# A change to a kernel

A Trainium2 kernel in raw Bass. Each change is traced through the code before it is run; then its result is given, and at the end why.

## The inputs

From the reference program:

~~~python
D_MODEL = 1024
BATCH = 1
SEQ = 256
DEPTH = 1
A_HEADS = 8
A_HEAD_DIM = 64
IDX_HEADS = 8
IDX_DIM = 32
TOPK_MAX = 256
Q_BLOCK = 128
REL_BUCKETS = 32
REL_MAX_DIST = 128
B_HEADS = 4
B_KEY_DIM = 128
B_VAL_DIM = 128
CHUNK = 64
N_EXPERTS = 32
TOP_K = 4
D_FF = 1024
SWIGLU_LIMIT = 7.0
SWIGLU_ALPHA = 1.702
EXPERT_BLOCK = 256
EPS = 1e-6
A_WIDTH = A_HEADS * A_HEAD_DIM
B_WIDTH = B_HEADS * B_VAL_DIM
IN_SPLITS = (A_WIDTH, A_WIDTH, A_WIDTH,
             IDX_HEADS * IDX_DIM, IDX_HEADS, IDX_DIM,
             B_HEADS * B_KEY_DIM, B_HEADS * B_KEY_DIM,
             B_WIDTH, B_WIDTH,
             D_MODEL, D_MODEL)
IN_WIDTH = sum(IN_SPLITS)
kernel_name = "hybrid_dsa_hgrn2_moe_block"
_drawn_inputs = setup_inputs
def setup_inputs(seed: int = 0) -> dict:
    key = jax.random.key(seed)
    ks = jax.random.split(key, 18)
    nrm = jax.random.normal
    f32 = jnp.float32
    return {
        "x": nrm(ks[0], (BATCH, SEQ, D_MODEL), f32),
        "w_in": nrm(ks[1], (DEPTH, D_MODEL, IN_WIDTH), f32) * D_MODEL ** -0.5,
        "w_up_a": nrm(ks[2], (DEPTH, A_WIDTH, D_MODEL), f32) * A_WIDTH ** -0.5,
        "w_up_b": nrm(ks[3], (DEPTH, B_WIDTH, D_MODEL), f32) * B_WIDTH ** -0.5,
        "w_out": nrm(ks[4], (DEPTH, D_MODEL, D_MODEL), f32) * D_MODEL ** -0.5,
        "norm_mix": 1.0 + 0.1 * nrm(ks[5], (DEPTH, D_MODEL), f32),
        "norm_ffn": 1.0 + 0.1 * nrm(ks[6], (DEPTH, D_MODEL), f32),
        "norm_final": 1.0 + 0.1 * nrm(ks[7], (D_MODEL,), f32),
        "hgrn_norm": 1.0 + 0.1 * nrm(ks[8], (DEPTH, B_HEADS, B_VAL_DIM), f32),
        "lb_logits": 0.5 * nrm(ks[9], (DEPTH + 1, B_HEADS * B_KEY_DIM), f32),
        "rel_bias": 0.5 * nrm(ks[10], (REL_BUCKETS, A_HEADS), f32),
        "w_router": nrm(ks[11], (DEPTH, D_MODEL, N_EXPERTS), f32) * D_MODEL ** -0.5,
        "b_router": 0.01 * nrm(ks[12], (DEPTH, N_EXPERTS), f32),
        "w_gu": nrm(ks[13], (DEPTH, N_EXPERTS, D_MODEL, 2 * D_FF), f32) * D_MODEL ** -0.5,
        "b_gu": 0.01 * nrm(ks[14], (DEPTH, N_EXPERTS, 2 * D_FF), f32),
        "w_down": nrm(ks[15], (DEPTH, N_EXPERTS, D_FF, D_MODEL), f32) * D_FF ** -0.5,
        "b_down": 0.01 * nrm(ks[16], (DEPTH, N_EXPERTS, D_MODEL), f32),
    }
def setup_inputs(seed=0):
    import zlib
    import numpy as np
    out = dict(_drawn_inputs(seed))
    spreads = {}
    factors = {'b_gu': 8.0, 'b_down': 8.0}
    for name, (base, spread) in spreads.items():
        noise = np.random.default_rng([zlib.crc32(name.encode()), seed]).standard_normal(out[name].shape)
        drawn = base * np.exp(spread * noise) if base else spread * noise
        out[name] = __import__('jax').numpy.asarray(drawn.astype(out[name].dtype))
    for name, factor in factors.items():
        out[name] = (out[name] * factor).astype(out[name].dtype)
    return out
~~~

## The kernel

This version passes the check below. Parts that the changes do not touch are left out, as marked.

~~~python
import math
from contextlib import ExitStack
import numpy as np
import concourse.bass as bass
from concourse import mybir
F32 = mybir.dt.float32
F32R = mybir.dt.float32r
I32 = mybir.dt.int32
U32 = mybir.dt.uint32
ALU = mybir.AluOpType
ACT = mybir.ActivationFunctionType
AX = mybir.AxisListType
P = 128
D, S = 1024, 256
NT = S // P
NJ = D // P
AH, AD = 8, 64
IH, ID = 8, 32
TOPK = min(256, S // 4)
BH, BD = 4, 128
NE, TOP_K, FF = 32, 4, 1024
BUCKETS, MAX_DIST = 32, 128
EPS = 1e-6
LIMIT, ALPHA = 7.0, 1.702
SLOTS = 64
# ... lines 26 to 32 left out
IN_COLS = {"iq": 1536, "aq": 0, "ak": 512, "av": 1024, "bq": 1832, "bf": 2344, "bi": 2856,
           "bg": 3368, "ga0": 3880, "ga1": 4392, "gb0": 4904, "gb1": 5416}
ORDER = ["iq", "aq", "ak", "av", "bq", "bf", "bi", "bg", "ga0", "ga1", "gb0", "gb1"]
# ... lines 36 to 38 left out
CHUNK = 4096
HALF = CHUNK // 2
N_PRE = len(ORDER) + 4
RAW = 3
SPLIT = 6
UP_A, UP_B, OUT0, OUT1 = range(len(ORDER), N_PRE)
# ... lines 45 to 70 left out
def shape_constants():
    i = np.arange(P)
    cols = np.full((P, 1), -0.5, np.float32)
    consts = np.concatenate([
        np.eye(P), i[:, None] < i[None, :], np.ones((P, P)),
        np.where(i[None, :] <= i[:, None], 0.0, NONCAUSAL),
        np.broadcast_to(np.arange(S + SLOTS), (P, S + SLOTS)), cols,
# ... lines 78 to 88 left out
def build(nc, x, w_in, w_up_a, w_up_b, w_out, norm_mix, norm_ffn, norm_final, hgrn_norm, lb_logits,
          rel_bias, w_router, b_router, w_gu, b_gu, w_down, b_down, consts, levels, onehot, out):
    ctx = ExitStack()
    with ctx:
        def sb(name, words, dt=F32, parts=P):
            return ctx.enter_context(nc.sbuf_tensor(name, [parts, words], dt))
        def sem(name):
            return ctx.enter_context(nc.semaphore(name))
# ... lines 97 to 122 left out
        qk_region, silu_g = qk_silu[:, 0:3072], qk_silu[:, 3072:CHUNK]
# ... lines 124 to 130 left out
        psum = ctx.enter_context(nc.psum_tensor("psum", [P, 8, 512], F32))
        rel_rows = nc.dram_tensor("rel_rows", (AH, SHIFTS, PITCH + 1), F32)
        def banks(a, b):
            return psum[:, a:b, :].rearrange("p b n -> p (b n)")
        ident, before, ones, noncausal = (cst[:, i * P:(i + 1) * P] for i in range(4))
# ... lines 136 to 151 left out
        crossT = qk_region[:, 1024:1536].rearrange("p (h t) -> p h t", h=BH)
# ... lines 153 to 158 left out
        hq, hk, hf, hprod = (hg[:, i * 1024:(i + 1) * 1024] for i in range(4))
        y_b_high, y_b_low = hg_r[:, 0:1024], hg_r[:, 1024:2048]
# ... lines 161 to 185 left out
        minus_half = take(1)
        lb0, lb1, lbm, lb, lb_rest = (take(BH) for _ in range(5))
        tiny_lb = tiny[:, at[0] - 5 * BH:at[0] - 3 * BH]
        g_hgrn = take(BH)
# ... lines 190 to 192 left out
        o_ss, o_rs = take(NT * BH), take(NT * BH)
# ... lines 194 to 233 left out
        y_a_low_ready, y_b_high_ready, y_b_low_ready = (
            sem("y_a_low_ready"), sem("y_b_high_ready"), sem("y_b_low_ready"))
        evacuated = [sem("evacuated0"), sem("evacuated1")]
        rel_done, rel_row_ready = sem("rel_done"), sem("rel_row_ready")
        sig_ready = sem("sig_ready")
        score_mm, relu_ready, masks_ready, bias_ready = (
            sem("score_mm"), sem("relu_ready"), sem("masks_ready"), sem("bias_ready"))
        logits_mm, logits_ready, max_ready, exp_ready, probs_ready = (
            sem("logits_mm"), sem("logits_ready"), sem("max_ready"), sem("exp_ready"), sem("probs_ready"))
        probsT_mm, probsT_ready, ya_mm, ya_ready = (
            sem("probsT_mm"), sem("probsT_ready"), sem("ya_mm"), sem("ya_ready"))
# ... lines 245 to 253 stand in the diff
        ffn_gain_in, gu_bias_in, down_bias_in, final_gain_in = (
            sem(n) for n in ("ffn_gain_in", "gu_bias_in", "down_bias_in", "final_gain_in"))
        h2T_ready, h2T_ready_act = sem("h2T_ready"), sem("h2T_ready_act")
        h2_ready, h2T_mm, router_mm, router_max, router_exp, sel_ready, pos_mm = (
            sem(n) for n in ("h2_ready", "h2T_mm", "router_mm", "router_max",
                             "router_exp", "sel_ready", "pos_mm"))
        table_ready, last_trip_ready = sem("table_ready"), sem("last_trip_ready")
        h2_ready_act, wr_ready, pick0_ready = sem("h2_ready_act"), sem("wr_ready"), sem("pick0_ready")
# ... lines 262 to 299 left out
        def _(sp):
            for r in range(NT):
                sp.dma_start(xr[:, r, :], x[0, r * P:(r + 1) * P, :]).then_inc(x_in[r], 16)
            for n in range(SPLIT):
                s = slot_of(n)
                if n == RAW:
                    sp.wait_ge(rel_row_ready, 1)
                    sp.dma_start(rel_rows.ap(), rel_row.unsqueeze(1).broadcast_to([AH, SHIFTS, PITCH + 1])).then_inc(
# ... lines 308 to 322 left out
                c0 = IN_COLS[ORDER[n]]
                w = IDX_W if n == 0 else 512
                sp.dma_start(slot_in(n), w_in_v[:, :, c0:c0 + w]).then_inc(w_loaded[s], 16)
            for n in range(SPLIT, OUT0):
                s = slot_of(n)
                for half in range(2):
# ... lines 329 to 332 left out
                    if n < len(ORDER):
                        c0, j0 = IN_COLS[ORDER[n]], 4 * half
# ... lines 335 to 342 left out
                        sp.wait_ge(w_used[RAW - 1], turn_of(SPLIT - 1))
                        sp.dma_start(slot4(slot_of(OUT0 + c)), out_v[:, 4 * c:4 * c + 4, :]).then_inc(
                            w_loaded[slot_of(OUT0 + c)], 16)
            def load_chunk(e, p, c):
                src = gu_v[bass.ds(e, 1), :, 2 * c:2 * c + 2, :].rearrange("e p j n -> (e p) j n")
                sp.dma_start(homes[GU_HOME[p][c]].rearrange("p (j n) -> p j n", j=2), src).then_inc(gu_loaded[p][c // 2], 16)
            def load_pair(e, p, n):
                src = gu_v[bass.ds(e, 1), :, 4 * n:4 * n + 4, :].rearrange("e p j n -> (e p) (j n)")
                sp.dma_start(gu_pair[p][n], src).then_inc(gu_loaded[p][n], 16)
# ... lines 352 to 358 stand in the diff
            load_chunk(0, 0, 3)
            sp.wait_ge(merge_mm, NJ // 2)
            load_chunk(0, 0, 1)
            load_down(1, 1, 0)
            sp.wait_ge(merged_low_ready, NJ // 2)
            load_chunk(1, 1, 0)
            sp.wait_ge(w_used[slot_of(OUT0)], turn_of(SPLIT - 1) + 1)
            load_chunk(0, 0, 2)
# ... lines 367 to 453 left out
        def _(pe):
            mm = nc.tensor.matmul
            def transposes(src, bank0, done):
                for r in range(NT):
# ... lines 458 to 460 left out
                    dst = banks(bank0 + 2 * r, bank0 + 2 * r + 2).rearrange("p (j t) -> p j t", j=NJ)
# ... lines 462 to 469 left out
            def half_T(n, half):
                (high, low), b = split_parts(n, IN_FORM), 2 * (n % 2) + half
                for c in range(2):
                    dst = psum[:, b, c * S:(c + 1) * S]
                    cols = slice((2 * half + c) * P, (2 * half + c + 1) * P)
# ... lines 475 to 482 left out
            def half_tok(n, half):
                (high, low), b = split_parts(n, IN_FORM), 2 * (n % 2) + half
                rows = slice(half * P, (half + 1) * P)
                for j in range(NJ):
                    mm(psum[:, b, :], hT_high[:, j, rows], high[:, j, :], start=(j == 0), stop=False)
                    mm(psum[:, b, :], hT_low[:, j, rows], high[:, j, :], start=False, stop=False)
                if half == 0:
                    low_part(n)
                for j in range(NJ):
                    last = mm(psum[:, b, :], hT_high[:, j, rows], low[:, j, :], start=False, stop=(j == NJ - 1))
                return last
            def rows_T(n, half, amid=None):
                high, low = split_parts(n, IN_FORM)
                rows = range(4 * half, 4 * half + 4)
                dst = [psum[:, 2 * (n % 2) + c // 2, (c % 2) * S:(c % 2 + 1) * S] for c in range(4)]
                for c in range(4):
                    cols = slice(c * P, (c + 1) * P)
                    for j in rows:
                        mm(dst[c], high[:, j, cols], hT_high[:, j, :], start=(j == 0 and c % 2 == 0), stop=False,
                           skip_group_check=True)
                        mm(dst[c], high[:, j, cols], hT_low[:, j, :], start=False, stop=False, skip_group_check=True)
                    if c == 0 and amid:
                        amid()
                low_part(n, half)
                for c in range(4):
                    cols = slice(c * P, (c + 1) * P)
                    for j in rows:
# ... lines 510 to 516 stand in the diff
                    toks, dst = slice(r * P, (r + 1) * P), psum[:, 2 * (n % 2) + r, :]
# ... lines 518 to 523 stand in the diff
                    for j in rows:
                        last = mm(dst, hT_high[:, j, toks], low[:, j, :], start=False, stop=(j == NJ - 1),
                                  skip_group_check=True)
                return last
            def project(n, half, amid=None):
                if half == 0 or n >= SPLIT:
                    pe.wait_ge(high_ready, parts_before(n) + half + 1)
                if half == 0 and n >= 2:
                    pe.wait_ge(evacuated[n % 2], n // 2)
                if n < SPLIT:
                    last = half_tok(n, half) if ORDER[n] == "av" else half_T(n, half)
# ... lines 535 to 541 stand in the diff
                mm(psum[:, 7, :], idx_region[:, 512:640], idx_region[:, 512:1024], start=True, stop=True)
            pe.wait_ge(ident_in, 16)
            transposes(lambda r: (xn_ready, r + 1), 0, xT_done)
            pe.wait_ge(rel_in, 32)
            mm(psum[0:AH, 7, 0:PITCH + 1], rel_sb, oh_dist, start=True, stop=True).then_inc(rel_done, 1)
            pe.wait_ge(hT_ready, NT)
            pe.wait_ge(w_loaded[slot_of(0)], 16)
            w0 = slot_in(0)
            for m in range(2):
# ... lines 551 to 560 left out
            def scores(r):
                keys = (r + 1) * P
                for m in range(2):
                    for g in range(4):
                        rows = slice(g * ID, (g + 1) * ID)
                        last = mm(psum[:, 4 + g, m * keys:(m + 1) * keys], iqT[rows, m, r * P:(r + 1) * P],
                                  ik4[rows, 0:keys], start=True, stop=True)
                last.then_inc(score_mm, 1)
            def logits(r):
                keys = (r + 1) * P
                for m in range(4):
                    for a in range(2):
                        rows = slice(a * AD, (a + 1) * AD)
                        dst = banks(4, 8)[:, (4 * a + m) * keys:(4 * a + m + 1) * keys]
                        last = mm(dst, qT[rows, m, r * P:(r + 1) * P], kT[rows, m, 0:keys], start=True, stop=True)
                last.then_inc(logits_mm, 1)
            def probs_T(rnd):
                dst = banks(4, 6).rearrange("p (g q) -> p g q", q=P)
# ... lines 579 to 583 left out
            def values():
                dst = banks(4, 6).rearrange("p (m q) -> p m q", m=4)
                for h in range(AH):
                    rows = slice((h % 2) * AD, (h % 2 + 1) * AD)
                    cols = slice(h * AD, (h + 1) * AD)
                    at = 4 * (h % 2) + h // 2
                    mm(dst[rows, h // 2, :], v_a[:, 0, cols], pT0[:, at, :], start=True, stop=False)
                    last = mm(dst[rows, h // 2, P:S], v_a[:, 1, cols], pT1[:, at, :], start=False, stop=True)
                last.then_inc(ya_mm, 1)
            def diagonal():
                pe.wait_ge(hgrn_ready, 1)
                dst = banks(6, 8).rearrange("p (g t) -> p g t", t=P)
                for g in range(BH * NT):
                    for n in range(4):
                        block, cols = slice(32 * n, 32 * n + 32), slice(g * P + 32 * n, g * P + 32 * n + 32)
                        last = mm(dst[block, g, block], hk[:, cols], hq[:, cols], start=True, stop=True)
                last.then_inc(diag_mm, 1)
            def level(l):
                pe.wait_ge(level_ready, l + 1)
                dst = psum[:, 6 + l % 2, :]
                if l == LEVELS - 2:
                    for g in range(BH * NT):
                        for n in range(2):
                            at = g * P + 64 * n
                            last = mm(dst[64 * n:64 * n + 32, g * 64 + 32 * n:g * 64 + 32 * n + 32], hk[:, at:at + 32],
                                      hq[:, at + 32:at + 64], start=True, stop=True)
                elif l < LEVELS - 2:
                    for g in range(BH * NT):
                        for n in range(4):
                            cols = slice(g * P + 32 * n, g * P + 32 * n + 32)
                            odd = hq[:, cols].rearrange("p (n a l) -> p a n l", a=2, l=1 << l)[:, 1]
                            last = mm(dst[32 * n:32 * n + 32, g * 64 + 16 * n:g * 64 + 16 * n + 16], hk[:, cols], odd,
                                      start=True, stop=True)
                elif l < LEVELS:
                    for g in range(BH * NT):
                        odd = hq[:, g * P:(g + 1) * P].rearrange("p (n a l) -> p a n l", a=2, l=1 << l)[:, 1]
                        keys = P if l < LEVELS - 1 else P // 2
                        last = mm(dst[0:keys, g * 64:(g + 1) * 64], hk[:, g * P:g * P + keys], odd, start=True, stop=True)
                else:
                    for h in range(BH):
                        last = mm(dst[:, h * P:(h + 1) * P], hk[:, h * S:h * S + P], hq[:, h * S + P:(h + 1) * S],
# ... lines 625 to 651 left out
            project(7, 0, amid=diagonal)
# ... lines 653 to 681 left out
            for h in range(BH):
                cols = slice(h * P, (h + 1) * P)
# ... lines 684 to 686 left out
            last.then_inc(o_mm, 1)
            project(11, 1)
            def up(n, m, y_high, y_low):
                high, low = split_parts(n, UP_FORM)
                dst = psum[:, m // 2, (m % 2) * S:(m % 2 + 1) * S]
                cols = slice(m * P, (m + 1) * P)
                tok = [slice(k * S, (k + 1) * S) for k in range(4)]
# ... lines 694 to 699 left out
            pe.wait_ge(o_normed, 1)
            ob = hq.rearrange("p (r h e) -> p r h e", r=NT, h=BH)
            dst = banks(6, 8).rearrange("p (h t) -> p h t", h=BH)
            for h in range(BH):
                for r in range(NT):
                    last = nc.tensor.transpose(dst[:, h, r * P:(r + 1) * P], ob[:, r, h, :], ident)
            last.then_inc(yb_mm, 1)
            pe.wait_ge(ya_ready, 1)
            pe.wait_ge(y_a_low_ready, 1)
            pe.wait_ge(high_ready, parts_before(UP_A) + 2)
            low_part(UP_A, 1)
            pe.wait_ge(evacuated[0], len(ORDER) // 2)
            for m in range(NJ):
                if m == NJ // 2:
                    pe.wait_ge(evacuated[1], len(ORDER) // 2)
                last = up(UP_A, m, y_a_high, y_a_low)
# ... lines 716 to 722 stand in the diff
            halves = [(r, half) for r in range(NT) for half in range(2)]
            def residual():
                pe.wait_ge(x_parts_ready, 3)
                for r, half in halves:
                    cols = slice(r * D + half * 512, r * D + (half + 1) * 512)
                    mm(psum[:, 4 + 2 * r + half, :], ident_r, x_high[:, cols], start=True, stop=False,
                       skip_group_check=True)
                    last = mm(psum[:, 4 + 2 * r + half, :], ident_r, x_low[:, cols], start=False, stop=True,
                              skip_group_check=True)
                last.then_inc(y_mm, 1)
            for m in range(NJ):
# ... lines 734 to 737 left out
                last = up(UP_B, m, y_b_high, y_b_low)
                if m % 2:
                    last.then_inc(merge_mm, 1)
            def h2_transposes(r):
                dst = banks(2 * r, 2 * r + 2).rearrange("p (j t) -> p j t", j=NJ)
# ... lines 743 to 761 left out
            def out_product(r, half, c):
                dst, toks, cols = psum[:, 4 + 2 * r + half, :], slice(r * P, (r + 1) * P), slice(half * 512, (half + 1) * 512)
# ... lines 764 to 792 left out
            for n in range(4):
                rows = slice(32 * n, 32 * n + 32)
                mm(psum[rows, 1, 0:3 * NE], before[:, rows], sel_pad, start=True, stop=False, skip_group_check=True)
            for n in range(4):
                rows = slice(32 * n, 32 * n + 32)
                mm(psum[rows, 1, NE:3 * NE], ones[:, rows], sel[:, 0, :].unsqueeze(1).broadcast_to([P, 2, NE]),
                   start=False, stop=False, skip_group_check=True)
            for n in range(4):
                rows = slice(32 * n, 32 * n + 32)
                last = mm(psum[rows, 1, 2 * NE:3 * NE], ones[:, rows], sel[:, 1, :], start=False, stop=True,
# ... lines 803 to 816 left out
            def combine(r, half):
                rows = slice(half * SLOTS, (half + 1) * SLOTS)
                return mm(psum[:, 4 + 2 * r + half, :], combT_sb[rows, r * P:(r + 1) * P], y_sb[rows, :],
# ... lines 820 to 839 left out
            def gate_up_bias(i):
                pe.wait_ge(comb_ready, i + 1)
                for b in range(2):
                    for half in range(2):
                        rows = slice((2 * b + half) * NE, (2 * b + half + 1) * NE)
                        mm(psum[half * 64:half * 64 + 64, b, :], which_expert[rows, :],
                           bias_gu[rows, :].rearrange("p (m h q) -> p h m q", h=2, q=4)[:, half],
# ... lines 847 to 953 left out
            for r, half in halves:
                rows = slice((2 * r + half) * NE, (2 * r + half + 1) * NE)
                mm(psum[:, 4 + 2 * r + half, :], gatesT_sb[rows, r * P:(r + 1) * P], bias_dn[rows, :],
# ... lines 957 to 961 left out
        def _(act):
# ... lines 963 to 966 left out
            f(row_max[0][:, 1:2], row_max[0][:, 0:1], ACT.Square)
# ... lines 968 to 970 left out
            for r in range(NT):
                act.wait_ge(x_in[r], 16)
                f(junk, xr[:, r, :], ACT.Square, accum_out=ss[:, r:r + 1]).then_inc(squares, 1)
                act.wait_ge(squares, r + 1)
            for dst, src in [
                (tiny_lb, lb_logits), (g_hgrn, hgrn_norm),
# ... lines 977 to 980 left out
            def take_high(n, half=0):
                s = slot_of(n)
                if n < SPLIT:
                    act.wait_ge(w_loaded[s], 16 * turn_of(n))
                    f(slot_r[high_slot(n)][:, :], ring[:, s, :], ACT.Copy).then_inc(high_ready, 1)
                else:
                    act.wait_ge(half_loaded[s][half], 16 * half_turn(n))
                    words = slice(half * HALF, (half + 1) * HALF)
                    f(slot_r[high_slot(n)][:, words], ring[:, s, words], ACT.Copy).then_inc(high_ready, 1)
            for r in range(NT):
                act.wait_ge(hT_ready, r + 1)
                cols = slice(r * P, (r + 1) * P)
                f(hT_high[:, :, cols], hT[:, :, cols], ACT.Copy).then_inc(hT_high_ready, 1)
# ... lines 994 to 1001 left out
            def proj(n):
                return banks(2 * (n % 2), 2 * (n % 2) + 2)
# ... lines 1004 to 1006 left out
            f(qk_region[:, 0:1024], proj(1), ACT.Copy).then_inc(evacuated[1], 1)
            act.wait_ge(score_mm, 1)
            f(work[:, :], banks(4, 8), ACT.Relu, scale=ID ** -0.5).then_inc(relu_ready, 1)
            take_high(4)
            chunk_done(2)
            f(kT, proj(2).rearrange("p (m t) -> p m t", m=4), ACT.Copy).then_inc(evacuated[0], 1)
            act.wait_ge(score_mm, 2)
            f(work0[:, :].rearrange("p (g k) -> p g k", g=4), psum[:, 4:8, 0:2 * P], ACT.Relu,
              scale=ID ** -0.5).then_inc(relu_ready, 1)
            take_high(5)
            chunk_done(3)
            f(va_region[:, :], proj(3), ACT.Copy).then_inc(evacuated[1], 1)
# ... lines 1019 to 1021 left out
            f(hq, proj(4), ACT.Sigmoid).then_inc(sig_ready, 1)
# ... lines 1023 to 1025 left out
            f(hf, proj(5), ACT.Sigmoid).then_inc(evacuated[1], 1)
# ... lines 1027 to 1034 left out
            f(vb_region, proj(6), ACT.Copy).then_inc(evacuated[0], 1)
            take_high(8, 1)
            def copy_probsT(rnd):
                act.wait_ge(probsT_mm, rnd + 1)
                src = banks(4, 6).rearrange("p (h s q) -> p h s q", h=4, s=2)
                f(pT0[:, 4 * rnd:4 * rnd + 4, P:S], src[:, :, 0, :], ACT.Copy)
                f(pT1[:, 4 * rnd:4 * rnd + 4, :], src[:, :, 1, :], ACT.Copy).then_inc(probsT_ready, 1)
            chunk_done(7)
            f(silu_g, proj(7), ACT.Sigmoid).then_inc(sig_ready, 1)
# ... lines 1044 to 1052 left out
            f(pT0[:, :, 0:P], banks(4, 6).rearrange("p (h q) -> p h q", h=AH), ACT.Copy).then_inc(probsT_ready, 1)
# ... lines 1054 to 1056 left out
            f(y_a_high, banks(4, 6), ACT.Copy).then_inc(ya_ready, 1)
            for g in range(4):
                act.dma_start(bias_gu[g * NE:(g + 1) * NE, :], b_gu[0][:, (g // 2) * FF:(g // 2 + 1) * FF]).then_inc(
                    gu_bias_in, 16)
            act.dma_start(g_ffn, norm_ffn[0].rearrange("(p j) -> p j", j=NJ)).then_inc(ffn_gain_in, 16)
            chunk_done(9)
            f(sig_a[:, 1024:2048], proj(9), ACT.Sigmoid).then_inc(evacuated[1], 1)
            take_high(11, 0)
            take_high(11, 1)
            chunk_done(10)
            f(sig_b[:, 0:1024], proj(10), ACT.Sigmoid).then_inc(evacuated[0], 1)
# ... lines 1068 to 1080 stand in the diff
                f(out_high_words[c][:, words], ring[:, slot_of(OUT0 + c), words], ACT.Copy).then_inc(high_ready, 1)
            act.wait_ge(w_loaded[slot_of(OUT0)], 16 * (turn_of(SPLIT - 1) + 1))
            out_w_to_high(0, 0)
            out_w_to_high(0, 1)
            f(ident_r, ident, ACT.Copy).then_inc(x_parts_ready, 1)
            act.wait_ge(x_back, 32)
            f(x_high, work[:, :], ACT.Copy).then_inc(x_parts_ready, 1)
            for b in range(NJ // 2):
                act.wait_ge(merge_ready, b + 1)
                f(merged_high[:, 2 * b:2 * b + 2, :], sig_a[:, b * 512:(b + 1) * 512].rearrange("p (m t) -> p m t", m=2),
                  ACT.Copy).then_inc(merged_high_ready, 1)
# ... lines 1092 to 1095 left out
            def copy_h2T(r):
                act.wait_ge(h2T_mm, 2 * r + 2)
                f(h2T[:, 4:8, r * P:(r + 1) * P], psum[:, 2 * r + 1, :].rearrange("p (j t) -> p j t", j=4),
                  ACT.Copy).then_inc(h2T_ready_act, 1)
            for n in range(2 * NT):
# ... lines 1101 to 1103 left out
                if n % 2 == 0:
                    f(h2[:, n // 2, :, 0:64], psum[:, 4 + n, :].rearrange("p (q j) -> p j q", j=NJ),
                      ACT.Copy).then_inc(h2_ready_act, 1)
# ... lines 1107 to 1110 left out
                f(work0[:, 512:1024], psum[:, 4 + n, :], ACT.Square, scale=D ** -0.5,
# ... lines 1112 to 1114 left out
            f(xg_sb, psum[:, 3, :], ACT.Copy).then_inc(xg_rows_ready, 1)
# ... lines 1116 to 1122 left out
            def item(i, last=False):
                act.wait_ge(gate_ready, i + 1)
                f(sig_sb, gate_sb, ACT.Sigmoid, scale=ALPHA).then_inc(sigm_ready, 1)
                act.wait_ge(actT_mm, i + 1)
                f(actT_sb, psum[:, 2, :], ACT.Copy).then_inc(actT_ready, 1)
                act.wait_ge(combT_mm, i + 1)
                f(combT_sb, psum[:, 0, 0:NT * P], ACT.Copy).then_inc(combT_ready, 1)
                if not last:
                    act.wait_ge(xg_mm, i + 2)
                    f(xg_sb, psum[:, 3, :], ACT.Copy).then_inc(xg_rows_ready, 1)
                act.wait_ge(y_mm, i + 2)
                f(y_sb, psum[:, 2, :], ACT.Copy).then_inc(y_ready, 1)
# ... lines 1135 to 1139 left out
            for n in range(2 * NT):
                act.wait_ge(all_mm, n + 1)
                f(hg[:, n * 512:(n + 1) * 512], psum[:, 4 + n, :], ACT.Square, scale=D ** -0.5,
                  accum_out=ms[:, n:n + 1]).then_inc(final_ss, 1)
            for r in range(NT):
                act.wait_ge(gained, 2 * (r + 1))
                act.wait_ge(final_rs, r + 1)
                f(out_sb[:, r, 512:D], out_sb[:, r, 512:D], ACT.Copy, scale=rs[:, r:r + 1]).then_inc(out_ready_act, 1)
# ... lines 1148 to 1150 left out
        def _(dve):
            v = nc.vector
            steps = [0]
            def link(ins):
                steps[0] += 1
                ins.then_inc(dve_step, 1)
                dve.wait_ge(dve_step, steps[0])
            def bc(ap, shape):
                return ap.broadcast_to(shape)
# ... lines 1160 to 1164 left out
            for r in range(NT):
                dve.wait_ge(xT_done, r + 1)
                v.tensor_tensor(hT[:, :, r * P:(r + 1) * P], banks(2 * r, 2 * r + 2).rearrange("p (j t) -> p j t", j=NJ),
                                bc(g_mix.unsqueeze(2), [P, NJ, P]), ALU.mult).then_inc(hT_ready, 1)
# ... lines 1169 to 1171 left out
            link(v.tensor_tensor(lbm, lb0, lb1, ALU.max))
            v.tensor_tensor(lb0, lb0, lbm, ALU.subtract)
            v.tensor_tensor(lb1, lb1, lbm, ALU.subtract).then_inc(lb_shifted, 1)
            for r in range(NT):
                dve.wait_ge(hT_high_ready, r + 1)
                cols = slice(r * P, (r + 1) * P)
                v.tensor_tensor(hT_low[:, :, cols], hT[:, :, cols], hT_high[:, :, cols].bitcast(F32),
                                ALU.subtract).then_inc(hT_low_ready, 1)
            def take_low(n, half=0):
                dve.wait_ge(high_ready, parts_before(n) + half + 1)
                words = slice(0, CHUNK) if n < SPLIT else slice(half * HALF, (half + 1) * HALF)
                v.tensor_tensor(slot_r[slot_of(n)][:, words], ring[:, slot_of(n), words],
                                slot_r[high_slot(n)][:, words].bitcast(F32), ALU.subtract).then_inc(low_ready, 1)
            take_low(1)
            dve.wait_ge(lb_exp, 1)
            link(v.tensor_tensor(lbm, lb0, lb1, ALU.add))
            link(v.reciprocal(lbm, lbm))
            link(v.tensor_tensor(lb, lb0, lbm, ALU.mult))
            v.tensor_scalar(lb_rest, lb, -1.0, 1.0, ALU.mult, ALU.add)
            def proj(n):
                return banks(2 * (n % 2), 2 * (n % 2) + 2)
# ... lines 1193 to 1197 left out
            def top_keys(n, r, sc, relu, between=None):
                dve.wait_ge(relu_ready, n)
                link(v.tensor_scalar(sc, relu[:, 0, :], w_idx[:, r, 0:1], None, ALU.mult))
                for at in range(1, IH):
                    h = 4 * (at % 2) + at // 2
                    link(v.scalar_tensor_tensor(sc, relu[:, at, :], w_idx[:, r, h:h + 1], sc, ALU.mult, ALU.add))
                own = sc[:, r * P:(r + 1) * P]
                link(v.tensor_tensor(own, own, noncausal, ALU.add))
                for k in range(TOPK // 8):
                    if k == 5 and between:
                        take_low(between)
                    link(v.max(top8, sc))
                    link(v.match_replace(sc, top8, sc, TAKEN))
                link(v.tensor_scalar(sc, sc, TAKEN, DROPPED, ALU.not_equal, ALU.mult))
                v.tensor_tensor(own, own, noncausal, ALU.add).then_inc(masks_ready, 1)
# ... lines 1213 to 1223 left out
            v.scalar_tensor_tensor(hq, proj(4), BD ** -0.5, hq, ALU.mult, ALU.mult).then_inc(evacuated[0], 1)
            take_low(6, 0)
            take_low(6, 1)
            def biased_logits(n, r, bias):
# ... lines 1228 to 1230 left out
                v.scalar_tensor_tensor(probs[r], banks(4, 8)[:, 0:AH * keys].rearrange("p (h s) -> p h s", h=AH),
                                       AD ** -0.5, bias, ALU.mult, ALU.add).then_inc(logits_ready, 1)
            def row_maxima(n, r):
                dve.wait_ge(logits_ready, n + 1)
                link(v.tensor_reduce(row_max[r], probs[r], AX.X, ALU.max))
# ... lines 1236 to 1240 left out
            for h in range(BH):
                fh = hf[:, h * S:(h + 1) * S]
                last = v.tensor_scalar(fh, fh, lb_rest[:, h:h + 1], lb[:, h:h + 1], ALU.mult, ALU.add)
            link(last)
            v.tensor_scalar(hk, hf, -1.0, 1.0, ALU.mult, ALU.add).then_inc(hgrn_ready, 1)
# ... lines 1246 to 1250 left out
            link(v.tensor_tensor(mixT, banks(6, 8).rearrange("p (g t) -> p g t", t=P),
                                 bc(ident.unsqueeze(1), [P, BH * NT, P]), ALU.mult))
            v.tensor_tensor(hq, hq, hf, ALU.mult).then_inc(level_ready, 1)
# ... lines 1254 to 1256 left out
            products = hf
            def next_level(l, products):
                dve.wait_ge(level_mm, l + 1)
                size = 1 << l
                if l == LEVELS:
                    v.tensor_copy(crossT, psum[:, 6 + l % 2, :].rearrange("p (h t) -> p h t", h=BH)).then_inc(mix_ready, 1)
# ... lines 1263 to 1265 left out
                data = psum[:, 6 + l % 2, :].rearrange("p (g n l) -> p g n l", g=BH * NT, l=size)
                n = 64 // size
                if l == LEVELS - 2:
                    for k in range(2):
                        keys = slice(64 * k, 64 * k + 32)
                        v.copy_predicated(odd[keys, :, k], bc(mask.unsqueeze(1), [P, BH * NT, n, size])[keys, :, k],
                                          data[keys, :, k])
                else:
                    keys = P if l < LEVELS - 1 else P // 2
                    v.copy_predicated(odd[0:keys], bc(mask.unsqueeze(1), [P, BH * NT, n, size])[0:keys], data[0:keys])
                pairs = products.rearrange("p (n a) -> p n a", a=2)
                nb = 512 // size
                q2 = hq.rearrange("p (n a l) -> p n a l", a=2, l=size)
                k2 = hk.rearrange("p (n a l) -> p n a l", a=2, l=size)
                grown = hprod[:, offset[0]:offset[0] + nb]
                offset[0] += nb
                v.tensor_tensor(q2[:, :, 1, :], q2[:, :, 1, :], bc(pairs[:, :, 0:1], [P, nb, size]), ALU.mult)
                v.tensor_tensor(grown, pairs[:, :, 0], pairs[:, :, 1], ALU.mult)
                v.tensor_tensor(k2[:, :, 0, :], k2[:, :, 0, :], bc(pairs[:, :, 1:2], [P, nb, size]),
# ... lines 1285 to 1287 left out
            def normalise(n, r):
                keys = (r + 1) * P
                dve.wait_ge(exp_ready, n)
                link(v.reciprocal(den[r], den[r]))
                v.tensor_tensor(probs[r], probs[r], bc(den[r].unsqueeze(2), [P, AH, keys]),
# ... lines 1293 to 1298 left out
            v.tensor_tensor(silu_g, proj(7), silu_g, ALU.mult).then_inc(evacuated[1], 1)
# ... lines 1300 to 1304 left out
            take_low(10, 0)
            products = next_level(4, products)
            take_low(10, 1)
            products = next_level(5, products)
            dve.wait_ge(ya_ready, 1)
            v.tensor_tensor(y_a_low, banks(4, 6), y_a_high.bitcast(F32), ALU.subtract).then_inc(y_a_low_ready, 1)
            take_low(11, 0)
            products = next_level(6, products)
            take_low(11, 1)
# ... lines 1314 to 1334 stand in the diff
                v.tensor_tensor(out_low_words[c][:, words], ring[:, slot_of(OUT0 + c), words],
                                out_high_words[c][:, words].bitcast(F32), ALU.subtract).then_inc(low_ready, 1)
            for n in range(2):
                dve.wait_ge(evacuated[n], len(ORDER) // 2)
            for b in range(NJ // 2):
                cols = slice(b * 512, (b + 1) * 512)
                if b < NJ // 2 - 1:
                    dve.wait_ge(up_a_mm, b + 1)
                else:
# ... lines 1344 to 1350 left out
            def merged_to_low(b):
                m = slice(2 * b, 2 * b + 2)
# ... lines 1353 to 1355 left out
                v.tensor_tensor(merged_low[:, m, :], sig_a[:, b * 512:(b + 1) * 512].rearrange("p (m t) -> p m t", m=2),
                                merged_high[:, m, :].bitcast(F32), ALU.subtract).then_inc(merged_low_ready, 1)
            dve.wait_ge(up_a_ready, NJ // 2)
            for b in range(NJ // 2):
                cols = slice(b * 512, (b + 1) * 512)
                dve.wait_ge(merge_mm, b + 1)
                link(v.tensor_tensor(merge_b, psum[:, b, :], sig_b[:, cols], ALU.mult))
                v.tensor_tensor(sig_a[:, cols], merge_b, sig_a[:, cols], ALU.add).then_inc(merge_ready, 1)
# ... lines 1364 to 1372 left out
            v.tensor_tensor(wr3, wr3, bc(g_ffn.unsqueeze(2), [P, NJ, NE]), ALU.mult).then_inc(wr_ready, 1)
            def route(r):
                dve.wait_ge(router_mm, r + 1)
                dve.wait_ge(rs_ready, NT + r + 1)
                link(v.scalar_tensor_tensor(r_logits[:, r, :], psum[:, 2 * r, 0:NE], rs[:, r:r + 1], router_b,
                                            ALU.mult, ALU.add))
                link(v.max(r_top[:, r, :], r_logits[:, r, :]))
                link(v.max_index(itiny[:, r * 8:(r + 1) * 8], r_top[:, r, :], r_logits[:, r, :]))
                link(v.tensor_tensor(choice[:, r], bc(iota[:, 0:NE].unsqueeze(1), [P, TOP_K, NE]),
                                     bc(itiny[:, r * 8:r * 8 + TOP_K].unsqueeze(2), [P, TOP_K, NE]), ALU.is_equal))
                v.tensor_reduce(sel[:, r, :], choice[:, r].rearrange("p k e -> p e k"), AX.X, ALU.add).then_inc(sel_ready, 1)
# ... lines 1384 to 1387 left out
            def rows_out(r):
                dve.wait_ge(out_mm, 2 * r + 2)
                stream = psum[:, 5 + 2 * r, :].rearrange("p (q j) -> p j q", j=NJ)
                for tiles in (slice(0, 4), slice(4, 8)):
# ... lines 1392 to 1403 left out
            link(v.tensor_scalar(pos, sel, -1.0e4, 1.0e4, ALU.mult, ALU.add))
            dve.wait_ge(pos_mm, 1)
            link(v.tensor_tensor(pos, pos, psum[:, 1, 0:NT * NE].rearrange("p (r e) -> p r e", r=NT), ALU.add))
# ... lines 1407 to 1412 left out
            link(v.tensor_scalar(n_over, counts, float(SLOTS), None, ALU.is_gt))
            for c in range(2, S // SLOTS):
                link(v.scalar_tensor_tensor(n_over, counts, float(c * SLOTS), n_over, ALU.is_gt, ALU.add))
            link(v.tensor_tensor_scan(cum, n_over, sel_pad[:, NT * NE:], 0.0, ALU.add, ALU.add))
            link(v.tensor_scalar(odd_steps, iota[0:1, 0:S * TOP_K // SLOTS:2], cum[0:1, NE - 1:NE], None, ALU.is_lt))
            link(v.tensor_reduce(half_over, odd_steps, AX.X, ALU.add))
            v.tensor_scalar(table[0:1, 2 * TAB:2 * TAB + 1], half_over, float(NE // 2 - 1), None,
                            ALU.add).then_inc(last_trip_ready, 1)
            link(v.tensor_scalar(table[0:1, 2 * TAB + 1:2 * TAB + 2], half_over, 2.0, float(NE - 3), ALU.mult, ALU.add))
            g_rows = g_ffn.rearrange("p (h c) -> p c h", h=2)
            def rows_to_columns(n):
                dve.wait_ge(gather_mm, n)
                v.tensor_tensor(xgT_sb.rearrange("p (c h s) -> p c h s", c=4, h=2),
                                psum[:, 3, :].rearrange("p (c h s) -> p c h s", c=4, h=2),
                                bc(g_rows.unsqueeze(3), [P, 4, 2, SLOTS]), ALU.mult).then_inc(xg_ready, 1)
            rows_to_columns(1)
            dve.wait_ge(router_exp, 1)
            link(v.reciprocal(r_den, r_den))
            link(v.tensor_tensor(r_gate, r_gate, bc(r_den.unsqueeze(2), [P, NT, TOP_K]), ALU.mult))
            for r in range(NT):
                last = v.tensor_tensor(choice_g[:, r], choice[:, r], bc(r_gate[:, r, :].unsqueeze(2), [P, TOP_K, NE]),
                                       ALU.mult)
            link(last)
            for r in range(NT):
                last = v.tensor_reduce(gates[:, r, :], choice_g[:, r].rearrange("p k e -> p e k"), AX.X, ALU.add)
            link(last)
            v.tensor_copy(gates4, bc(gates.unsqueeze(2), [P, NT, 4, NE])).then_inc(gates_ready, 1)
# ... lines 1440 to 1449 left out
            def combine_one_hots(i, first=False):
                e, s0 = (i, 0) if first else item_of(i)
                dve.wait_ge(y_mm, i + 1)
                for r in range(NT):
                    v.tensor_scalar(comb[:, r, :].rearrange("p (a s) -> p a s", a=2),
                                    bc(iota[:, bass.ds(s0, SLOTS)].unsqueeze(1), [P, 2, SLOTS]),
                                    pos[:, r, bass.ds(e, 1)], gates[:, r, bass.ds(e, 1)], ALU.is_equal, ALU.mult)
                v.tensor_copy(which_expert, bc(expert_ident[:, bass.ds(e, 1)], [P, SLOTS])).then_inc(comb_ready, 1)
            def item(t, p, first=False, last_one=False):
# ... lines 1459 to 1465 left out
                if last_one or (first and p == 0):
# ... lines 1467 to 1471 left out
                    v.scalar_tensor_tensor(act_sb.rearrange("p (q m) -> p m q", q=4),
                                           lin_sb.rearrange("p (m q) -> p m q", q=4), 1.0,
                                           sig_sb.rearrange("p (m q) -> p m q", q=4), ALU.add,
# ... lines 1475 to 1484 left out
                v.scalar_tensor_tensor(lin_sb, lin_sb, 1.0, gate_sb, ALU.add, ALU.mult).then_inc(moe_dve, 1)
# ... lines 1486 to 1492 left out
            cum_row = bc(cum[0:1, :].unsqueeze(1), [1, over, NE])
            link(v.tensor_tensor(over_le, cum_row, bc(iota[0:1, 0:over].unsqueeze(2), [1, over, NE]), ALU.is_le))
            link(v.tensor_reduce(over_e, over_le, AX.X, ALU.add))
            link(v.tensor_tensor(over_le, over_le, cum_row, ALU.mult))
            link(v.tensor_reduce(over_before, over_le, AX.X, ALU.max))
            link(v.tensor_tensor(over_before, iota[0:1, 0:over], over_before, ALU.subtract))
            link(v.tensor_scalar(over_before, over_before, 1.0, float(S // SLOTS - 1), ALU.add, ALU.min))
            link(v.tensor_scalar(over_none, over_e, float(NE), float(S // SLOTS), ALU.is_equal, ALU.mult))
            link(v.tensor_tensor(over_before, over_before, over_none, ALU.max))
# ... lines 1502 to 1514 left out
            for n in range(2 * NT):
                dve.wait_ge(final_ss, n + 1)
                cols = slice((n % 2) * 512, (n % 2 + 1) * 512)
# ... lines 1518 to 1525 left out
        def _(pool):
            g = nc.gpsimd
            steps = [0]
            def root(dst, src, width, n, done):
                g.tensor_scalar(src, src, 1.0 / width, EPS, ALU.mult, ALU.add).then_inc(pool_step, 1)
                steps[0] += 1
                pool.wait_ge(pool_step, steps[0])
                g.tensor_tensor(dst, src, minus_half.broadcast_to([P, n]), ALU.pow).then_inc(done, 1)
            g.memset(row_max[0][:, 0:1], 0.0)
            g.memset(idx_region[:, 512:1024], 0.0).then_inc(cell_zero, 1)
            g.memset(minus_half, -0.5).then_inc(half_set, 1)
            pool.wait_ge(half_set, 1)
            for r in range(NT):
                pool.wait_ge(squares, r + 1)
                root(rs[:, r:r + 1], ss[:, r:r + 1], D, 1, rs_ready)
            pool.wait_ge(bias_in, 16 * 2 * P // SHIFTS)
            for n, (sc, bias, keys) in enumerate(((score1, bias1, S), (score0, bias0, P))):
# ... lines 1543 to 1549 stand in the diff
            g.memset(combT_sb, 0.0).then_inc(combT_ready, 1)
            pool.wait_ge(out_mm, 2 * NT)
            g.memset(y_sb, 0.0).then_inc(y_ready, 1)
            def mean_root(r, done):
                g.tensor_scalar(ms[:, 2 * r:2 * r + 1], ms[:, 2 * r:2 * r + 1], ms[:, 2 * r + 1:2 * r + 2], EPS,
                                ALU.add, ALU.add).then_inc(pool_step, 1)
                steps[0] += 1
                pool.wait_ge(pool_step, steps[0])
                g.tensor_tensor(rs[:, r:r + 1], ms[:, 2 * r:2 * r + 1], minus_half, ALU.pow).then_inc(done, 1)
# ... lines 1559 to 1566 left out
def kernel(**inputs):
# ... lines 1568 to 1571 left out
    arrays["in_lb_logits"] = np.ascontiguousarray(
        inputs["lb_logits"].reshape(2, BH, P).transpose(2, 0, 1).reshape(P, 2 * BH))
# ... lines 1574 to 1583 left out
~~~

## The check

Each version is built for the chip and then run in the instruction-level simulator with its race detector on. The run must end, and the outputs must be finite and agree with the reference within bounds. A version can fail by a data race, a semaphore race, a deadlock, NaN or inf, wrong values, a read of memory that it has not written, or a refusal by the build. The simulator fills memory that was never written with NaN and refuses most reads of bytes that still belong to an earlier tile. The race detector takes semaphore waits and drains, with what follows from them, as order. Queue order serves between TensorE's matmuls and transposes, except in the row-tile case below; on another engine it does not order a compute instruction's write after an earlier compute instruction's read, whatever the distance. It also counts as data races, when nothing orders them, two engines on one PSUM bank and 32-partition quadrant, reads included; two matmuls from different row tiles of one tiling mode into one bank and quadrant; and two Pool instructions in which different Q7 cores both read or both write the same 16 partitions, the cores being counted from each operand's start partition. A wait on an engine's compute instruction covers its earlier compute instructions. Most reads of SBUF or PSUM bytes last written under another tensor's name are refused, padding included.

## Change 1, to the kernel above

~~~diff
--- before.py
+++ after.py
@@ -245,9 +245,8 @@
         lb_shifted, lb_exp, dve_step = sem("lb_shifted"), sem("lb_exp"), sem("dve_step")
         hgrn_ready, diag_mm, level_ready, level_mm, mix_ready = (
             sem("hgrn_ready"), sem("diag_mm"), sem("level_ready"), sem("level_mm"), sem("mix_ready"))
-        o_mm, o_squared, o_squares, o_rs_ready, o_normed, yb_mm, yb_ready = (
-            sem(n) for n in ("o_mm", "o_squared", "o_squares", "o_rs_ready", "o_normed",
-                             "yb_mm", "yb_ready"))
+        o_mm, o_gated, o_squared, o_squares, o_rs_ready, o_normed, yb_mm = (
+            sem(n) for n in ("o_mm", "o_gated", "o_squared", "o_squares", "o_rs_ready", "o_normed", "yb_mm"))
         up_a_mm, up_a_ready = sem("up_a_mm"), sem("up_a_ready")
         merge_mm, merge_ready, out_mm = sem("merge_mm"), sem("merge_ready"), sem("out_mm")
         merged_high_ready, merged_low_ready = sem("merged_high_ready"), sem("merged_low_ready")
@@ -352,7 +351,7 @@
             def load_down(e, p, c):
                 src = down_v[bass.ds(e, 1), :, 4 * c:4 * c + 4, :].rearrange("e p m n -> (e p) m n")
                 sp.dma_start(slot4(DOWN_HOME[p][c]), src).then_inc(down1_loaded if c else down0_loaded[p], 16)
-            sp.wait_ge(yb_ready, 1)
+            sp.wait_ge(o_gated, 2)
             load_down(0, 0, 1)
             sp.wait_ge(half_used[slot_of(UP_A)][1], half_turn(UP_A))
             load_chunk(0, 0, 0)
@@ -510,7 +509,7 @@
                         last = mm(dst[c], low[:, j, cols], hT_high[:, j, :], start=False, stop=(j == NJ - 1),
                                   skip_group_check=True)
                 return last
-            def rows_tok(n, half):
+            def rows_tok(n, half, amid=None):
                 high, low = split_parts(n, IN_FORM)
                 rows = range(4 * half, 4 * half + 4)
                 for r in range(NT):
@@ -518,6 +517,8 @@
                     for j in rows:
                         mm(dst, hT_high[:, j, toks], high[:, j, :], start=(j == 0), stop=False, skip_group_check=True)
                         mm(dst, hT_low[:, j, toks], high[:, j, :], start=False, stop=False, skip_group_check=True)
+                    if r == 0 and amid:
+                        amid()
                 low_part(n, half)
                 for r in range(NT):
                     toks, dst = slice(r * P, (r + 1) * P), psum[:, 2 * (n % 2) + r, :]
@@ -535,7 +536,8 @@
                     if half:
                         last.then_inc(w_used[slot_of(n)], 1)
                 else:
-                    last = rows_tok(n, half) if ORDER[n] == "bi" else rows_T(n, half, amid)
+                    rows = rows_tok if ORDER[n] in ("bi", "bg") else rows_T
+                    last = rows(n, half, amid)
                     last.then_inc(half_used[slot_of(n)][half], 1)
             pe.wait_ge(cell_zero, 1)
             for _ in range(4):
@@ -716,7 +718,6 @@
                 if m % 2 and m < NJ - 1:
                     last.then_inc(up_a_mm, 1)
             last.then_inc(half_used[slot_of(UP_A)][1], 1)
-            pe.wait_ge(y_b_high_ready, 1)
             pe.wait_ge(y_b_low_ready, 1)
             pe.wait_ge(high_ready, parts_before(UP_B) + 2)
             low_part(UP_B, 1)
@@ -1068,13 +1069,17 @@
             take_high(12, 0)
             take_high(12, 1)
             act.wait_ge(o_mm, 1)
-            f(hk, banks(6, 8), ACT.Square).then_inc(o_squared, 1)
+            f(hk[:, 0:512], psum[:, 6, :], ACT.Square, scale=BD ** -0.5).then_inc(o_squared, 1)
+            act.wait_ge(o_gated, 1)
+            f(hk[:, 512:1024], psum[:, 7, :], ACT.Square, scale=BD ** -0.5).then_inc(o_squared, 1)
             act.dma_start(wr_sb, w_router[0].rearrange("(p j) e -> p (j e)", j=NJ)).then_inc(router_w_in, 16)
             take_high(13, 0)
             chunk_done(11)
             f(sig_b[:, 1024:2048], proj(11), ACT.Sigmoid).then_inc(evacuated[1], 1)
-            act.wait_ge(yb_ready, 1)
-            f(y_b_high, hf, ACT.Copy).then_inc(y_b_high_ready, 1)
+            act.wait_ge(yb_mm, 1)
+            for h in range(BH):
+                cols = slice(h * S, (h + 1) * S)
+                f(y_b_high[:, cols], banks(6, 8)[:, cols], ACT.Copy, scale=g_hgrn[:, h:h + 1]).then_inc(y_b_high_ready, 1)
             take_high(13, 1)
             def out_w_to_high(c, part):
                 words = slice(part * HALF, (part + 1) * HALF)
@@ -1314,21 +1319,24 @@
             next_level(7, products)
             take_low(12, 0)
             take_low(12, 1)
+            dve.wait_ge(o_mm, 1)
+            v.tensor_tensor(hq[:, 512:1024], psum[:, 7, :], silu_g[:, 512:1024], ALU.mult).then_inc(o_gated, 1)
             dve.wait_ge(o_squared, 1)
-            v.tensor_reduce(o_ss, hk.rearrange("p (g e) -> p g e", e=BD), AX.X, ALU.add).then_inc(o_squares, 1)
+            v.tensor_tensor(hq[:, 0:512], psum[:, 6, :], silu_g[:, 0:512], ALU.mult).then_inc(o_gated, 1)
+            dve.wait_ge(o_squared, 2)
+            link(v.tensor_reduce(o_ss, hk.rearrange("p (g e) -> p g e", e=BD), AX.X, ALU.add))
+            v.tensor_scalar(o_ss, o_ss, EPS, None, ALU.add).then_inc(o_squares, 1)
+            dve.wait_ge(o_gated, 2)
             dve.wait_ge(o_rs_ready, 1)
             o3 = hq.rearrange("p (g e) -> p g e", e=BD)
-            v.tensor_tensor(o3, banks(6, 8).rearrange("p (g e) -> p g e", e=BD),
-                            bc(o_rs.unsqueeze(2), [P, NT * BH, BD]), ALU.mult).then_inc(o_normed, 1)
+            v.tensor_tensor(o3, o3, bc(o_rs.unsqueeze(2), [P, NT * BH, BD]), ALU.mult).then_inc(o_normed, 1)
             take_low(13, 0)
-            dve.wait_ge(yb_mm, 1)
             for h in range(BH):
                 cols = slice(h * S, (h + 1) * S)
-                last = v.scalar_tensor_tensor(hf[:, cols], banks(6, 8)[:, cols], g_hgrn[:, h:h + 1], silu_g[:, cols],
-                                              ALU.mult, ALU.mult)
-            last.then_inc(yb_ready, 1)
-            dve.wait_ge(y_b_high_ready, 1)
-            v.tensor_tensor(y_b_low, hf, y_b_high.bitcast(F32), ALU.subtract).then_inc(y_b_low_ready, 1)
+                dve.wait_ge(y_b_high_ready, 2 * (h // 2) + 2)
+                last = v.scalar_tensor_tensor(y_b_low[:, cols], banks(6, 8)[:, cols], g_hgrn[:, h:h + 1],
+                                              y_b_high[:, cols].bitcast(F32), ALU.mult, ALU.subtract)
+            last.then_inc(y_b_low_ready, 1)
             def out_w_to_low(c, part):
                 words = slice(part * HALF, (part + 1) * HALF)
                 dve.wait_ge(high_ready, parts_before(OUT0 + c) + part + 1)
@@ -1543,7 +1551,7 @@
                 pool.wait_ge(masks_ready, n + 1)
                 g.tensor_tensor(bias, bias, sc.unsqueeze(1).broadcast_to([P, AH, keys]), ALU.add).then_inc(bias_ready, 1)
             pool.wait_ge(o_squares, 1)
-            root(o_rs, o_ss, BD, NT * BH, o_rs_ready)
+            g.tensor_tensor(o_rs, o_ss, minus_half.broadcast_to([P, NT * BH]), ALU.pow).then_inc(o_rs_ready, 1)
             pool.wait_ge(x_parts_ready, 2)
             g.tensor_tensor(x_low, work[:, :], x_high.bitcast(F32), ALU.subtract).then_inc(x_parts_ready, 1)
             pool.wait_ge(y_mm, 1)
~~~

### Trace

1. The diff, hunk by hunk.
- Semaphores: `yb_ready` removed, `o_gated` added.
- SP: the wait before `load_down(0, 0, 1)` becomes `o_gated >= 2`.
- PE: `rows_tok` gains `amid`, called after r == 0; "bg" (n = 7, banks 2 and 3) now uses `rows_tok`.
- PE: the wait on `y_b_high_ready` is removed; `y_b_low_ready` stays.
- ACT: the Square of banks 6 and 7 into `hk` is split per bank, with `scale=BD ** -0.5`; `y_b_high` is now four scaled copies out of `banks(6, 8)`.
- DVE: `hq` = bank × `silu_g`; EPS is added to `o_ss`; `o3` is scaled in place; `y_b_low` comes from PSUM, `g_hgrn` and `y_b_high`.
- Pool: `root(o_rs, ...)` becomes a bare `pow`.

2. Layout of the gate. `rows_tok(7, half)` writes `psum[:, 2 + r, :]`: partition = token of tile r, 512 columns = (h, e). `silu_g` = `qk_silu[:, 3072:4096]` becomes [token, (r, h, e)]. The pre-transpose output is read as `hq.rearrange("p (r h e) -> p r h e")`, so bank 6 is r = 0 and bank 7 is r = 1. `hq[:, 512:1024] = psum[:, 7, :] * silu_g[:, 512:1024]` pairs r = 1 with r = 1, and the other line pairs r = 0 with r = 0. `start=(j == 0)` fires once per bank, in half 0, and each r has its own bank. The layouts match.

3. `amid=diagonal` inside `rows_tok`. It writes banks 6 and 7 while the group in bank 2 is open. The Trainium skill, PSUM — Partial Sum Buffer, states that a first matmul clears written-bits only in its own bank, so bank 2 keeps its bits. The wait `hgrn_ready >= 1` now comes after 8 matmuls of half 0, as it did after c == 0 in `rows_T`; no wait moves relative to another.

4. Arithmetic. ACT gives (o / sqrt(128))², summed over e: the mean square. DVE adds EPS, Pool raises to -0.5. The old `root` computed sum/128 + EPS, then the same power. y = o · silu · rs, transposed, then × `g_hgrn[:, h]` with e on partitions; `dst` is "p (h t)" with 256 columns per head, matching `cols = slice(h * S, (h + 1) * S)`. High = rounded(psum · g), low = psum · g − high. The product is the old one reordered.

5. First use of banks 6 and 7. ACT after `o_mm >= 1` reads bank 6, `o_squared` = 1. DVE after `o_mm >= 1` reads bank 7, `o_gated` = 1. ACT waits `o_gated >= 1` and reads bank 7, `o_squared` = 2. DVE waits `o_squared >= 1` and reads bank 6, `o_gated` = 2. Can both engines sit on one bank? Bank 6: ACT, then DVE behind `o_squared >= 1`. Bank 7: DVE, then ACT behind `o_gated >= 1`. Neither wait needs the other's later step, so no cycle. Each semaphore has one incrementing engine.

6. PE transposes overwrite banks 6 and 7 after `o_normed >= 1`. `o_normed` is issued behind `o_squared >= 2` and `o_gated >= 2`, so all four reads are covered. The in-place `o3` multiply reads both `hq` halves behind `dve.wait_ge(o_gated, 2)`.

7. New write of `hq` after earlier readers. PE's level matmuls read `hq`; `o_mm` is on a later PE instruction, and a wait covers the earlier ones. Is DVE's own read of `hq` in `next_level` ordered? Those multiplies end in the increment at lines 1285 to 1287, left out; PE's `level(l)` waits `level_ready >= l + 1`, and the last multiply of the three carries the trailing call, so `o_mm` follows from it. `silu_g` was written by DVE with `evacuated[1]` for n = 7; `project(9, 0)` waits `evacuated[1] >= 4`, ahead of `o_mm`.

8. `o_ss`. The reduce waits `o_squared >= 2` and is linked; the EPS add reads it after the link and increments `o_squares`; Pool waits for it. Does dropping `root` upset `pool_step`? `steps[0]` is a Python counter and falls with the increments. `minus_half` is behind `half_set`. The `pow` has the operands `root` used.

9. Second use of the banks, after `yb_mm`. Heads 0 and 1 are columns 0 to 511 (bank 6), heads 2 and 3 bank 7. DVE waits: h = 0 → 2, h = 1 → 2, h = 2 → 4, h = 3 → 4. At value 2 ACT has finished bank 6 and moves to bank 7 while DVE reads bank 6; DVE enters bank 7 only at 4. The removed `dve.wait_ge(yb_mm, 1)` follows from ACT's wait. Each STT has one PSUM input, which the same skill page allows; pointer scalars do not count.

10. Aliasing of `y_b_high` and `y_b_low`: `hg_r[:, 0:1024]` and `[1024:2048]`, the offsets of `hq` and `hk`; the allocation lines are left out. If they share bytes, ACT overwrites `hq` behind `yb_mm`, which covers the transposes that read it, and follows from `o_normed`. DVE overwrites `hk` after its linked reduce. Each column read as `y_b_high` is written under that name first: h = 0, 1 at count 2, h = 2, 3 at count 4.

11. Removed PE wait. `y_b_low_ready` sits on the h = 3 instruction, behind `y_b_high_ready >= 4`, so all four high writes and earlier low writes are covered. Cycle check on ACT's new `yb_mm` wait: PE needs `o_normed` and `project(11, 1)`; ACT's `chunk_done(11)` comes earlier and depends on neither `yb_mm` nor later ACT work. DVE's `take_low(13, 0)` needs `take_high(13, 0)`, issued before that wait. `residual()` writes banks 4 to 7 later on PE, behind `y_b_low_ready` if called after it; the call site is left out, and its position is not in the diff.

12. SP's wait moves earlier, from after the transposes to `o_gated >= 2`. `DOWN_HOME[0][1]` is left out. The printed `qk_silu` is one CHUNK of 4096 words, and `silu_g` inside it had its last read in the `yb_ready` instruction; its last read is now the one raising `o_gated` to 2. `crossT` in `qk_region` is read by PE before `o_mm`, which `o_gated` follows. Does anything later on SP lose cover? `half_used[slot_of(UP_A)][1]` follows `yb_mm` on PE, so later loads stay behind the transposes. DVE's reads of `hf` (`products`) precede `o_gated`.

13. Operand legality. A float32r output with a pointer `scale` on Copy is new: pointer scale with Copy is printed at `out_sb`, float32r output at `take_high`, and the Trainium skill, ScalarE: Activation LUTs, gives scale as an immediate or per-partition operand applied before any function. An STT writing float32r writes a 4-byte element to SBUF; whether the builder has a further check, the Trainium skill does not say.

14. Weighing. No printed line shows an unordered access, cycle or changed value. The riskiest new access is DVE and ACT sharing banks 6 and 7, closed by `dve.wait_ge(y_b_high_ready, 2 * (h // 2) + 2)`, `o_gated >= 1` and `o_squared >= 1`. Residual risk lies in the unseen home of `load_down(0, 0, 1)` and the float32r STT output. The version is expected to pass.

Verdict before the run: it passes the check (chance of passing: 80 in 100).

### Result

The version passed the check.

## Why change 1 passed

A near version failed with a data race:

~~~text
PsumBankConflict: PSUM bank conflict (core 0): Activation READ(psum) and the earlier DVE READ(psum) both use PSUM bank 6, partitions 0-31, and nothing orders them: the earlier instruction is DVE instruction #143 and engine Activation is only synchronized with DVE instructions through #140.
Prior Instruction I-3449 : DVE TensorTensor wait:S[o_mm]>=1 out=[dt.float32@hg_set:[[4096, 128], [1, 1024]]] in=[dt.float32@psum_set+3072:[[4096, 128], [1, 1024]], dt.float32@qk_silu_set+3072:[[4096, 128], [1, 1024]]] op=AluOpType.mult  update:S[o_gated]++1
[cut]
~~~

From that version to this one (the hunks that bear on the fault; 2 others are left out):

~~~diff
--- before.py
+++ after.py
@@ -1070,5 +1070,7 @@
             take_high(12, 1)
             act.wait_ge(o_mm, 1)
-            f(hk, banks(6, 8), ACT.Square).then_inc(o_squared, 1)
+            f(hk[:, 0:512], psum[:, 6, :], ACT.Square, scale=BD ** -0.5).then_inc(o_squared, 1)
+            act.wait_ge(o_gated, 1)
+            f(hk[:, 512:1024], psum[:, 7, :], ACT.Square, scale=BD ** -0.5).then_inc(o_squared, 1)
             act.dma_start(wr_sb, w_router[0].rearrange("(p j) e -> p (j e)", j=NJ)).then_inc(router_w_in, 16)
             take_high(13, 0)
@@ -1319,8 +1321,11 @@
             take_low(12, 1)
             dve.wait_ge(o_mm, 1)
-            v.tensor_tensor(hq, banks(6, 8), silu_g, ALU.mult).then_inc(o_gated, 1)
+            v.tensor_tensor(hq[:, 512:1024], psum[:, 7, :], silu_g[:, 512:1024], ALU.mult).then_inc(o_gated, 1)
             dve.wait_ge(o_squared, 1)
-            v.tensor_reduce(o_ss, hk.rearrange("p (g e) -> p g e", e=BD), AX.X, ALU.add).then_inc(o_squares, 1)
-            dve.wait_ge(o_gated, 1)
+            v.tensor_tensor(hq[:, 0:512], psum[:, 6, :], silu_g[:, 0:512], ALU.mult).then_inc(o_gated, 1)
+            dve.wait_ge(o_squared, 2)
+            link(v.tensor_reduce(o_ss, hk.rearrange("p (g e) -> p g e", e=BD), AX.X, ALU.add))
+            v.tensor_scalar(o_ss, o_ss, EPS, None, ALU.add).then_inc(o_squares, 1)
+            dve.wait_ge(o_gated, 2)
             dve.wait_ge(o_rs_ready, 1)
             o3 = hq.rearrange("p (g e) -> p g e", e=BD)
@@ -1329,5 +1334,5 @@
             for h in range(BH):
                 cols = slice(h * S, (h + 1) * S)
-                dve.wait_ge(y_b_high_ready, h + 1)
+                dve.wait_ge(y_b_high_ready, 2 * (h // 2) + 2)
                 last = v.scalar_tensor_tensor(y_b_low[:, cols], banks(6, 8)[:, cols], g_hgrn[:, h:h + 1],
                                               y_b_high[:, cols].bitcast(F32), ALU.mult, ALU.subtract)
~~~

The riskiest place is PSUM banks 6 and 7, now read by both ACT (Square) and DVE (gate multiply) after `o_mm`. The rule is stated in the Trainium skill, PSUM — Partial Sum Buffer, and the message applies it: two engines on one bank and quadrant collide, reads against reads included, and colliding readers mostly get wrong data.

The near version broke it. I-3449, `v.tensor_tensor(hq, banks(6, 8), silu_g, ALU.mult)`, waited only on `o_mm >= 1` and read from `psum_set+3072` = 6 × 512, bank 6. The ACT read is not named; it is likely `f(hk, banks(6, 8), ACT.Square)`, which had the same single wait.

This version splits the reads by bank and crosses them. ACT starts on bank 6 and DVE on bank 7. `act.wait_ge(o_gated, 1)` guards ACT's read of bank 7, and `dve.wait_ge(o_squared, 1)` guards DVE's read of bank 6.

After the transposes, two heads of 256 columns share each bank. `dve.wait_ge(y_b_high_ready, 2 * (h // 2) + 2)` gives 2, 2, 4, 4, so DVE enters a bank only after ACT has left it. The near version's `h + 1` would let DVE read head 0 while ACT reads head 1, both in bank 6 (read from the code; the message shown does not report it). No run on a chip is shown.

The trace in hindsight. Step 5 decided it: the crossed waits on banks 6 and 7 close the conflict that the near version hit. Step 9 closed the second shared use, with counts 2, 2, 4, 4.



Steps 7, 11 and 12 rested on left-out lines: the `level_ready` increment, `chunk_done`, the `residual()` call site, `DOWN_HOME[0][1]` and the read of `crossT`. Steps 10 and 13 assumed the allocation and type of `hg_r`; step 2 inferred which token tile each bank holds from the `hq` view. The pass settles, for the builder and simulator, the earlier `load_down(0, 0, 1)`, the `y_b_low` output of `scalar_tensor_tensor` and the gate layout.

To carry over. When a change gives a PSUM result a second reader on another engine, list both engines' reads per bank and check that a wait separates them, since a shared wait on the matmul orders neither against the other. For per-head waits, count how many heads share a bank.
